# A change to a kernel

A Trainium2 kernel in raw Bass. Each change is traced through the code before it is run; then its result is given, and at the end why.

## The inputs

From the reference program:

~~~python
D_MODEL = 1024
BATCH = 1
SEQ = 512
DEPTH = 2
CHUNK = 64
Q_BLOCK = 128
EPS = 1e-6
MLA_HEADS = 6
MLA_Q_RANK = 256
MLA_KV_RANK = 128
MLA_NOPE = 64
MLA_ROPE = 32
MLA_V = 64
ROPE_THETA = 10000.0
DIFF_HEADS = 6
DIFF_QK = 32
DIFF_V = 2 * DIFF_QK
CH_HEADS = 4
CH_HD = 64
CH_LEFT = 8
CH_BAND = (CH_LEFT + 1) * CHUNK
REL_MAX = 256
N_REL = REL_MAX + CHUNK
MLA_WIDTH = MLA_HEADS * MLA_V
DIFF_WIDTH = DIFF_HEADS * DIFF_V
CH_WIDTH = CH_HEADS * CH_HD
MIX_WIDTH = MLA_WIDTH + DIFF_WIDTH + CH_WIDTH
IN_MLA = MLA_Q_RANK + MLA_KV_RANK + MLA_ROPE
IN_DIFF = 2 * DIFF_HEADS * 2 * DIFF_QK + DIFF_HEADS * DIFF_V
IN_CH = 3 * CH_WIDTH
IN_WIDTH = IN_MLA + IN_DIFF + IN_CH
D_FF = 2816
CONV_W = 3
HEAD_DIM = 64
ROT_DIM = HEAD_DIM // 4
ROPE_THETA_2 = 500000.0
A_Q_HEADS = 8
A_KV_HEADS = 2
A_WINDOW = 128
B_GROUPS = ((128, 1), (512, 4), (2048, 16))
N_B_GROUPS = 3
B_HEADS_PER_GROUP = 4
D_FF_2 = 4 * D_MODEL
PLE_DIM = 256
N_BRANCHES = 2
LN_EPS = 1e-5
B_W = B_HEADS * HEAD_DIM
def setup_inputs(seed=0):
    out = dict(first_inputs(seed))
    for name, value in second_inputs(seed + 1).items():
        if name != "x":
            out[name + "_2"] = value
    return out
def setup_inputs(seed=0):
    import zlib
    import numpy as np
    out = dict(_drawn_inputs(seed))
    spreads = {}
    factors = {'attn_norm': 3.848,
     'mla_q_norm': 8.0,
     'mla_kv_norm': 5.795,
     'diff_norm': 24.944,
     'mla_out_norm': 23.451,
     'chunk_out_norm': 26.044,
     'ffn_norm': 7.211,
     'ffn_conv_b': 6.729,
     'final_norm': 82.061,
     'b_gate_2': 114.825,
     'a_sink_2': 200.0,
     'b_ple_gate_2': 5.865}
    for name, (base, spread) in spreads.items():
        noise = np.random.default_rng([zlib.crc32(name.encode()), seed]).standard_normal(out[name].shape)
        drawn = base * np.exp(spread * noise) if base else spread * noise
        out[name] = __import__('jax').numpy.asarray(drawn.astype(out[name].dtype))
    for name, factor in factors.items():
        out[name] = (out[name] * factor).astype(out[name].dtype)
    return out
~~~

## The kernel

This version passes the check below. Parts that the changes do not touch are left out, as marked.

~~~python
import math
from contextlib import ExitStack
import numpy as np
import concourse.bass as bass
from concourse import mybir
F32 = mybir.dt.float32
F32R = mybir.dt.float32r
I32 = mybir.dt.int32
U8 = mybir.dt.uint8
ALU = mybir.AluOpType
ACT = mybir.ActivationFunctionType
AX = mybir.AxisListType
P = 128
S = 512
NTB = S // P
D = 1024
NC_ = D // P
# ... lines 18 to 24 left out
DIFF_H, DIFF_QK, DIFF_V = 6, 32, 64
CH_H, CH_HD, CHUNK, REL_MAX = 4, 64, 64, 256
# ... lines 27 to 32 left out
FF2_GROUPS = 4
# ... lines 34 to 52 left out
K2 = dict(wa=0, w0=384, w1=768, w2=896, cos=1024, sin=1536, sel=2048)
N_K2 = 2304
BANK = []
# ... lines 56 to 58 left out
USE = [BANK[:_i].count(BANK[_i]) for _i in range(len(BANK))]
class Seq:
    def __init__(self):
        self.unit = self.tile = self.part = self.vgrp = self.chunk = self.val = self.sq = self.norm = 0
# ... lines 63 to 74 left out
def build(nc, xt, weights, cols, k1, k2, relb, pos_row, pos_col, pt, out):
    ctx = ExitStack()
    with ctx:
        sem = lambda n: ctx.enter_context(nc.semaphore(n))
# ... lines 79 to 97 left out
        sq = [place(f"sq{i}", [P, S], F32, take(KB2)) for i in range(4)]
        rx = place("rx", [P, S], F32, take(KB2))
        tmp = [place(f"tmp{i}", [P, S], F32, take(KB2)) for i in range(3)]
# ... lines 101 to 107 left out
        bias = place("bias", [P, CH_H, S], F32, tab_at)
# ... lines 109 to 118 left out
        def carve(at, limit):
            pos = [at]
            def f(name, shape, dtype=F32):
                n = (4 * int(np.prod(shape[1:])) + 31) // 32 * 32
# ... lines 123 to 137 left out
        m_at = cm_at + 3 * KB2
        alibi = {}
        for b in range(2):
            two = [place(f"alibi{b}_{i}", [P, 1280], F32, m_at + i * 5120) for i in range(2)]
            last_one = place(f"alibi{b}_last", [P, 1280], F32, buf_at[b] + 8 * KB2)
# ... lines 143 to 149 stand in the diff
            c_ = carve(buf_at[b], buf_at[b] + 16 * KB2)
            mq[b] = [c_(f"mq{b}_{h}", [P, S]) for h in range(MLA_H)]
            mk[b] = [c_(f"mk{b}_{h}", [P, S]) for h in range(MLA_H)]
            cq[b] = [c_(f"cq{b}_{i}", [P, S]) for i in range(2)]
            ck[b] = [c_(f"ck{b}_{i}", [P, S]) for i in range(2)]
# ... lines 155 to 173 left out
        gate_s += [O2m(f"gate_o{i}", [P, S]) for i in range(4)]
        assert len(gate_s) == 2 * NC_
        O2p = carve(own_at, own_at + own)
        praw = O2p("praw", [P, 2, S])
        phi = O2p("phi", [P, 2, S], F32R)
# ... lines 179 to 184 stand in the diff
        rinv = lambda s: small[:, 48 + s % 16:49 + s % 16]
        esk = lambda s: small[:, 64 + s % 16:65 + s % 16]
        var = small[:, 80:112].rearrange("p (t w) -> p t w", w=8)
        sdv = small[:, 112:144].rearrange("p (t w) -> p t w", w=8)
        rst = small[:, 144:176].rearrange("p (t w) -> p t w", w=8)
# ... lines 190 to 196 left out
        def pcol(name, layer, j):
            c = COL[name, layer] + j
            if c < N_COLS:
                return col[:, c:c + 1]
            c += N_K2 - N_COLS
            return kc2[:, c:c + 1]
# ... lines 203 to 207 left out
        d_free = [sem(f"d_free{i}") for i in range(4)]
# ... lines 209 to 214 left out
        x_ready = sem("x_ready")
        val_ready = sem("val_ready")
        hi_ready = sem("hi_ready")
        lo_ready = sem("lo_ready")
        sq_ready = sem("sq_ready")
        sq_used = sem("sq_used")
        sum_done = sem("sum_done")
        x_summed = sem("x_summed")
# ... lines 223 to 229 left out
        act_step = sem("act_step")
        tab_ready = sem("tab_ready")
        tab_act = sem("tab_act")
        rope_done = sem("rope_done")
# ... lines 234 to 244 left out
        row_done = sem("row_done")
        row_ready = sem("row_ready")
        gate_ready = sem("gate_ready")
        wexp_in = sem("wexp_in")
        wexp = sem("wexp")
# ... lines 250 to 255 stand in the diff
                for qb in range(NTB):
                    n = P * (qb + 1)
                    maps = []
                    for m in range(2):
                        r = slice(64 * (h % 2) + 32 * m, 64 * (h % 2) + 32 * m + 32)
# ... lines 261 to 263 left out
                    slope = float(np.float32(2.0) ** np.float32(-8.0 * (h + 1) / DIFF_H))
                    ts.append(Task(maps, n, "diff", DIFF_QK ** -0.5, [vd[:, kb, h * 64:h * 64 + 64] for kb in range(qb + 1)],
                                   64 * (h % 2), dq[h // 2], qb, h % 2 == 0 and qb == 0, h % 2 == 1 and qb == NTB - 1,
                                   add=alibi[a][h][:, off:off + n], coef=-slope / DIFF_QK ** -0.5,
                                   alibi=DIFF_H * l + h + 1))
            for h in range(CH_H):
                for qb in range(NTB):
                    n = P * (qb + 1)
                    r = slice(64 * (h % 2), 64 * (h % 2) + 64)
                    ts.append(Task([(cq[b][h // 2][r, qb * P:(qb + 1) * P], ck[b][h // 2][r, 0:n])], n, "norm", CH_HD ** -0.5,
                                   [vc[:, kb, h * 64:h * 64 + 64] for kb in range(qb + 1)],
                                   64 * (h % 2), cq[b][h // 2], qb, h % 2 == 0 and qb == 0, h % 2 == 1 and qb == NTB - 1,
                                   add=bias[:, h, S - n:S]))
            for h in range(MLA_H):
                for qb in range(NTB):
                    n = P * (qb + 1)
                    ts.append(Task([(mq[b][h][0:MLA_QK, qb * P:(qb + 1) * P], mk[b][h][0:MLA_QK, 0:n])], n, "norm", MLA_QK ** -0.5,
                                   [vm[:, kb, h * 64:h * 64 + 64] for kb in range(qb + 1)],
                                   64 * (h % 2), mq[b][h - h % 2], qb, h % 2 == 0 and qb == 0, h % 2 == 1 and qb == NTB - 1,
                                   add=kc1[:, S - n:S]))
            return ts
        def tasks_2(l):
            ts = []
            for h in range(A_QH):
                for qb in range(NTB):
# ... lines 289 to 292 left out
                    ts.append(Task([(aq[h // 2][r, qb * P:(qb + 1) * P], ak[0 if kv == h % 2 else 1][r, k0 * P:k1_ * P])],
                                   n, "sink", HD ** -0.5, [v2[:, kb, kv * 64:kv * 64 + 64] for kb in range(k0, k1_)],
                                   64 * (h % 2), aq[h // 2], qb, h % 2 == 0 and qb == 0, h % 2 == 1 and qb == NTB - 1,
                                   add=kc2[:, K2["wa"] + off:K2["wa"] + off + n], sink=pcol("sink", l, h)))
            for g in range(B_G):
                for h in range(B_HG):
                    for qb in range(NTB):
# ... lines 300 to 306 left out
                        ts.append(Task([(bq[c][r, qb * P:(qb + 1) * P], bk[c][r, k0 * P:k1_ * P])], n, "raw", HD ** -0.5,
                                       [v2[:, kb, vo:vo + 64] for kb in range(k0, k1_)],
                                       64 * (h % 2), bq[c], qb, h % 2 == 0 and qb == 0, h % 2 == 1 and qb == NTB - 1,
                                       add=kc2[:, at:at + n], m=mb[:, g, qb, h:h + 1], d=db[:, g, qb, h:h + 1], g=g,
# ... lines 311 to 332 left out
        WBANK = (4, 5, 6, 7, 0, 1)
# ... lines 334 to 369 left out
        def _(pe):
            q = Seq()
            def product(out_ap, w, xx, first, last, need):
                if need is not None:
                    pe.wait_ge(lo_ready, need)
# ... lines 375 to 377 left out
            def tile(slot, bank, off, step, m, src, kcs, need, wait_unit=None, wait_free=None):
                if wait_unit is not None:
                    pe.wait_ge(w_split, wait_unit)
                if wait_free is not None:
                    pe.wait_ge(d_free[bank], wait_free)
# ... lines 383 to 388 left out
            def dense(n, src, nk, need=None, between=None):
                if need is not None and n > 1:
                    for j in range(2):
                        pe.wait_ge(w_split, q.unit + j + 1)
                        if USE[q.tile + j]:
                            pe.wait_ge(d_free[BANK[q.tile + j]], USE[q.tile + j])
                    for kc in range(nk):
                        if between and kc == between[0]:
                            between[1]()
                        pe.wait_ge(lo_ready, need + kc + 1)
# ... lines 399 to 411 left out
                def four(i, js):
                    for j in js:
                        free = USE[t0 + j]
                        tile((u0 + j) % 4, BANK[t0 + j], 0, P, P, src, kcs, need, i * 4 + (u0 + j + 1),
                             (i + free) if t0 >= 4 else (free if free else None)).then_inc(w_used, 1)
# ... lines 417 to 533 left out
            for l in range(L):
                a, b = in_buf[l], 1 - in_buf[l]
                A, B = (hi[a], lo[a]), (hi[b], lo[b])
# ... lines 537 to 548 left out
                def fill(it):
                    bank, slot = BANK[q.tile], q.unit % 4
# ... lines 551 to 589 left out
                    elif it == AT_READY:
# ... lines 591 to 594 left out
                        for b_ in (2, 3):
                            pe.wait_ge(d_free[b_], q.freed(b_))
                    elif it == AT_DIFF:
                        pe.wait_ge(d_free[bank], USE[q.tile])
                        pe.wait_ge(sq_ready, q.sq + 3)
# ... lines 600 to 603 left out
                        last.then_inc(sq_used, 3)
                        q.sq += 3
                        q.tile += 1
                    elif it == AT_CH:
                        pe.wait_ge(d_free[bank], USE[q.tile])
                        q.sq += 2
                        pe.wait_ge(sq_used, q.sq)
# ... lines 611 to 615 left out
                    elif it in (AT_OUT, AT_OUT2):
                        if it == AT_OUT:
                            pe.wait_ge(rs_ready, q.norm + 2)
                        for c in ((None, 0), (1, 2))[it == AT_OUT2]:
                            pe.wait_ge(d_free[BANK[q.tile]], USE[q.tile])
# ... lines 621 to 636 left out
                pe.wait_ge(sq_used, q.sq)
# ... lines 638 to 661 left out
            A, B = (hi[0], lo[0]), (hi[1], lo[1])
            M = (ohi, olo)
            def layer_norm():
                q.mu += NC_ - 1
                pe.wait_ge(x_summed, q.mu)
# ... lines 667 to 671 left out
                pe.wait_ge(sq_used, q.sq)
# ... lines 673 to 676 left out
            for l in range(L):
# ... lines 678 to 683 left out
                pe.wait_ge(rope_done, L * 7 + 17 * l + 5)
# ... lines 685 to 687 left out
                for k, src in enumerate((mb, db)):
                    for g in range(B_G):
                        bank = WBANK[3 * k + g]
# ... lines 691 to 697 left out
                for pair in range(2):
                    for g in range(B_G):
                        bank = WBANK[3 * pair + g]
# ... lines 701 to 704 left out
                pe.wait_ge(lo_ready, oneed + 6)
                for c in range(NC_):
                    tile(q.unit % 4, BANK[q.tile], 0, P, P, M, range(4), None, q.unit + 1, USE[q.tile]).then_inc(part_done, 1)
                    q.tile += 1
                    tile(q.unit % 4, BANK[q.tile], 4 * P, P, P, M, (4, 5), None, q.unit + 1, USE[q.tile]).then_inc(w_used, 1)
# ... lines 710 to 724 left out
                for r in range(2):
                    dense(4, A, NC_)
                    for j in range(4):
                        tile(q.unit % 4, BANK[q.tile], j * P, 4 * P, P, (phi, plo), (0, 1), pneed, q.unit + 1,
                             USE[q.tile]).then_inc(w_used if j == 3 else part_done, 1)
# ... lines 730 to 734 left out
        def _(dve):
# ... lines 736 to 738 left out
            def link(ins):
                step[0] += 1
                ins.then_inc(dve_step, 1)
                dve.wait_ge(dve_step, step[0])
            def tile_ready(last=True):
                if last:
                    dve.wait_ge(w_used, q.unit + 1)
                    q.unit += 1
                else:
                    dve.wait_ge(part_done, q.part + 1)
                    q.part += 1
            def free():
                b = d_free[BANK[q.tile]]
                q.tile += 1
                return b
            def low(src, dst, i):
                dve.wait_ge(hi_ready, q.chunk + 1)
                V.tensor_tensor(dst[1][:, i, :], src, dst[0][:, i, :].bitcast(F32), ALU.subtract).then_inc(lo_ready, 1)
                q.chunk += 1
            def produce(n, val, dst, at=0, where=None):
                where = where or (lambda i, k: tmp[k % 2][:, :])
                v0 = q.val
                for i in range(n + 1):
                    if i < n:
                        if i >= 2:
                            dve.wait_ge(lo_ready, q.chunk)
                        val(i, where(i, v0 + i)).then_inc(val_ready, 1)
# ... lines 766 to 784 stand in the diff
                    dve.wait_ge(hi_ready, q.chunk + 1)
                    V.scalar_tensor_tensor(out=dst[1][:, c, :], in0=x[:, c, :], scalar=gain(c), in1=dst[0][:, c, :].bitcast(F32),
                                           op0=ALU.mult, op1=ALU.subtract).then_inc(lo_ready, 1)
                    q.chunk += 1
                for c in range(NC_):
                    add_square(c)
            def factors(ranges, n_cols, eps, n_chunks, times=None):
                if n_chunks:
                    q.sq += n_chunks
                    dve.wait_ge(sq_used, q.sq)
# ... lines 795 to 797 left out
                for k, (c0, c1, n) in enumerate(ranges):
                    ins = V.tensor_scalar(var[:, :, c0:c1], ps[:, 4:8, c0:c1], 1.0 / n, eps, ALU.mult, ALU.add)
# ... lines 800 to 811 left out
            def attention(ts, slots, lam=None, side=None):
                n = len(ts)
                for it in range(n + 3):
                    if it < n:
                        t, pb = ts[it], slots(it)[0]
                        for m in range(len(t.maps)):
# ... lines 818 to 826 left out
                            V.tensor_tensor_reduce(out=p_ap, in0=s_ap, in1=t.more["add"], scale=1.0, scalar=-3.0e38,
                                                   op0=ALU.add, op1=ALU.max, accum_out=m_ap).then_inc(s_free, 1)
# ... lines 829 to 834 left out
                    if 1 <= it <= n:
# ... lines 836 to 840 left out
                        if t.kind == "diff":
# ... lines 842 to 845 left out
                            V.scalar_tensor_tensor(out=p0, in0=pb[(s + 1) % 6][:, 0:t.n], scalar=rinv(s + 1), in1=p0,
                                                   op0=ALU.mult, op1=ALU.add).then_inc(p_ready, 1)
# ... lines 848 to 858 left out
            swap8 = list(range(8, 16)) + list(range(8)) + list(range(16, 32))
# ... lines 860 to 890 left out
            def rope_96(t):
                if q.rope:
                    dve.wait_ge(rope_done, q.rope)
# ... lines 894 to 897 left out
                V.tensor_tensor(t[R, :], t[R, :], tmp[2][R, :], ALU.add).then_inc(rope_done, 1)
            def residual():
                for c in range(NC_):
                    tile_ready()
                    V.tensor_tensor(x[:, c, :], x[:, c, :], ps[:, BANK[q.tile], :], ALU.add).then_inc(free(), 1)
            kr = tmp[1]
            for l in range(L):
                a, b = in_buf[l], 1 - in_buf[l]
                A, B = (hi[a], lo[a]), (hi[b], lo[b])
# ... lines 907 to 915 left out
                V.reduce_sum(lamt[:, 0:2], tmp[2][:, 0:64].rearrange("p (a d) -> p a d", a=2), axis=AX.X).then_inc(tab_ready, 1)
                q.bca += 1
                dve.wait_ge(r_ready, l * 2 + 1)
                for i in range(6):
                    tile_ready()
                    scaled((dq + dk)[i][:, :], BANK[q.tile]).then_inc(free(), 1)
# ... lines 922 to 932 left out
                def side(it):
                    if it - 1 in FULL_END:
# ... lines 935 to 937 left out
                        scaled((cc + [kr] + cq[b] + ck[b])[i][r, :], BANK[q.tile], r).then_inc(free(), 1)
                        if i == 4:
                            dve.wait_ge(d_free[BANK[q.tile - 2]], USE[q.tile - 2] + 1)
                            rope_96(kr)
                    elif it == AT_STATS + 1:
                        q.sq += 3
                        dve.wait_ge(sq_used, q.sq)
                        sums = ps[:, BANK[q.tile], 0:8].rearrange("p (t w) -> p t w", w=2)
                        V.tensor_scalar(var[:, :, 0:1], sums[:, :, 0:1], 1.0 / 256, EPS, ALU.mult, ALU.add).then_inc(var_ready, 1)
                        V.tensor_scalar(var[:, :, 1:2], sums[:, :, 1:2], 1.0 / 128, EPS, ALU.mult, ALU.add).then_inc(free(), 1)
# ... lines 948 to 952 left out
                    elif it == AT_SPREAD + 1:
                        dve.wait_ge(bc_ready, q.norm)
                        for i in range(3):
                            gain = pcol("q_norm", l, i) if i < 2 else pcol("kv_norm", l, 0)
                            V.scalar_tensor_tensor(out=mval[i][:, :], in0=cc[i][:, :], scalar=gain, in1=ps[:, BANK[q.tile], :],
                                                   op0=ALU.mult, op1=ALU.mult).then_inc(free() if i else bc_used, 1)
                    elif it == AT_SPREAD + 3:
                        for i in range(3):
                            low(mval[i][:, :], (mhi, mlo), i)
                    elif AT_Q + 2 <= it < AT_Q + 2 + MLA_H:
                        t4 = q.tile
                        dve.wait_ge(d_free[BANK[t4]], USE[t4] + 1)
                        q.tile += 1
                        rope_96(mq[b][it - AT_Q - 2])
                        if it == AT_Q + 1 + MLA_H:
                            q.unit += 3
                            q.part += 4 + 3 + 3
                            q.tile += 3 + 4
# ... lines 971 to 981 stand in the diff
                        sums = ps[:, BANK[q.tile], 0:24].rearrange("p (t w) -> p t w", w=6)
                        V.tensor_scalar(var[:, :, 2:8], sums, 1.0 / 64, EPS, ALU.mult, ALU.add).then_inc(free(), 1)
                        sums = ps[:, BANK[q.tile], 0:4].rearrange("p (t w) -> p t w", w=1)
                        V.tensor_scalar(var[:, :, 1:2], sums, 1.0 / 256, EPS, ALU.mult, ALU.add).then_inc(free(), 1)
# ... lines 986 to 993 left out
                    elif it in (AT_OUT + 1, AT_OUT2 + 1):
                        dve.wait_ge(bc_ready, q.norm - (it == AT_OUT + 1))
                        for i in ((3, 4, 0), (1, 2))[it == AT_OUT2 + 1]:
                            V.scalar_tensor_tensor(out=outs[i][:, :], in0=outs[i][:, :], scalar=gains[i], in1=ps[:, BANK[q.tile], :],
                                                   op0=ALU.mult, op1=ALU.mult).then_inc(bc_used if i == 3 else free(), 1)
                outs = dq + cq[b] + [mq[b][0], mq[b][2], mq[b][4]]
# ... lines 1000 to 1006 stand in the diff
                    low(outs[i][:, :], A, i)
                dve.wait_ge(bc_ready, q.norm)
                def oval(i, o):
                    return V.scalar_tensor_tensor(out=o, in0=outs[5 + i][:, :], scalar=gains[5 + i], in1=ps[:, 4, :],
                                                  op0=ALU.mult, op1=ALU.mult)
                produce(3, oval, A, 5)
                for k in range(2):
                    link(V.memset(hb[k][:, 0:2], 0.0))
                residual()
                prep(lambda c: pcol("ffn_norm", l, c), B)
# ... lines 1017 to 1019 left out
                for g in FF1_GROUPS:
                    for c in range(g):
                        fc = ff + c
                        cw = lambda tap, j: pcol("conv", l, tap * 44 + j)
                        for k in range(2):
                            tile_ready()
                            scaled(hb[k][:, 2:S + 2], BANK[q.tile]).then_inc(free(), 1)
                        for k in range(2):
# ... lines 1028 to 1044 stand in the diff
                add_square(c)
            factors([(0, 1, D)], 1, EPS, 0)
            dve.wait_ge(bc_ready, q.norm)
            produce(NC_, lambda c, o: V.scalar_tensor_tensor(out=o, in0=x[:, c, :], scalar=pcol("final", 0, c), in1=ps[:, 4, :],
                                                             op0=ALU.mult, op1=ALU.mult),
                    (hi[0], lo[0]), where=lambda i, k: x[:, i, :])
            A, B = (hi[0], lo[0]), (hi[1], lo[1])
            cos2, sin2 = kc2[:, K2["cos"]:K2["cos"] + S], kc2[:, K2["sin"]:K2["sin"] + S]
            def layer_norm(l, which, last):
                g_, b_ = f"ln{which}_g", f"ln{which}_b"
# ... lines 1055 to 1059 left out
                for c in range(NC_):
                    V.tensor_tensor(x[:, c, :], x[:, c, :], ps[:, 3, :], ALU.add).then_inc(x_ready, 1)
                    q.x += 1
                    if c:
                        add_square(c - 1)
                add_square(NC_ - 1)
                factors([(0, 1, D)], 1, LN_EPS, 0)
                dve.wait_ge(bc_ready, q.norm)
                v0 = q.val
                for i in range(NC_ + 1):
                    if i < NC_:
                        if i >= 2:
                            dve.wait_ge(*((o_done, i - 1) if last else (lo_ready, q.chunk)))
                        V.scalar_tensor_tensor(out=tmp[(v0 + i) % 2][:, :], in0=x[:, i, :], scalar=pcol(g_, l, i),
                                               in1=ps[:, 4, :], op0=ALU.mult, op1=ALU.mult).then_inc(val_ready, 1)
                        q.val += 1
                    if i and not last:
                        dve.wait_ge(hi_ready, q.chunk + 1)
                        V.scalar_tensor_tensor(out=A[1][:, i - 1, :], in0=tmp[(v0 + i - 1) % 2][:, :], scalar=pcol(b_, l, i - 1),
                                               in1=A[0][:, i - 1, :].bitcast(F32), op0=ALU.add, op1=ALU.subtract).then_inc(lo_ready, 1)
                        q.chunk += 1
            dve.wait_ge(aux_in, 64 + 16 * L)
            for l in range(L):
                def rope_tile(dst, r):
                    tile_ready()
# ... lines 1085 to 1099 stand in the diff
                def dilated(it):
                    for j in range(N_ROPE):
                        if FILL_END[j] + 1 == it:
                            rope_tile((bq, bk)[j % 2][j // 2], B_RES[j // 4])
                attention(TASKS["2", l], slots_2, side=dilated)
                q.tile += N_GATE + N_CHAIN
                q.unit += N_GATE + N_CHAIN
                for c in range(4):
                    low(aq[c][:, :], (ohi, olo), c)
# ... lines 1109 to 1111 left out
                link(V.tensor_tensor(rowt[H4, :], m_[0][H4, :], m_[1][H4, :], ALU.max))
                link(V.tensor_tensor(rowt[H4, :], rowt[H4, :], m_[2][H4, :], ALU.max))
                for g in range(B_G):
                    V.tensor_tensor(m_[g][H4, :], m_[g][H4, :], rowt[H4, :], ALU.subtract).then_inc(wexp_in, 1)
                for g in range(B_G):
                    dve.wait_ge(wexp, 3 * l + g + 1)
                    link(V.tensor_tensor(d_[g][H4, :], d_[g][H4, :], m_[g][H4, :], ALU.mult))
                link(V.tensor_tensor(d_[0][H4, :], d_[0][H4, :], d_[1][H4, :], ALU.add))
                link(V.tensor_tensor(d_[0][H4, :], d_[0][H4, :], d_[2][H4, :], ALU.add))
# ... lines 1121 to 1123 left out
                for pair in range(2):
                    for g in range(B_G):
                        dve.wait_ge(wbc, 6 * l + 3 * pair + g + 1)
                        bank = WBANK[3 * pair + g]
# ... lines 1128 to 1130 left out
                    V.tensor_tensor(tmp[pair][:, :], bq[pair][:, :], bq[4 + pair][:, :], ALU.add).then_inc(val_ready, 1)
                for pair in range(2):
                    low(tmp[pair][:, :], (ohi, olo), 4 + pair)
                q.val += 2
                for c in range(NC_):
                    dve.wait_ge(lo_ready, q.chunk - 1)
                    o = tmp[q.val % 2]
                    for k in range(2):
                        dve.wait_ge(gate_ready, 2 * NC_ * l + 2 * c + k + 1)
                        tile_ready(last=(k == 1))
                        V.tensor_tensor((o, tmp[2])[k][:, :], gate_s[2 * c + k][:, :], ps[:, BANK[q.tile], :],
                                        ALU.mult).then_inc(free(), 1)
                    for k in (2, 1):
                        dve.wait_ge(d_free[BANK[q.tile - k]], USE[q.tile - k] + 1)
                    V.tensor_tensor(o[:, :], o[:, :], tmp[2][:, :], ALU.add).then_inc(val_ready, 1)
                    q.val += 1
                    low(o[:, :], B, c)
                for c in range(NC_):
                    tile_ready()
                    V.scalar_tensor_tensor(out=x[:, c, :], in0=x[:, c, :], scalar=ALPHA, in1=ps[:, BANK[q.tile], :],
                                           op0=ALU.mult, op1=ALU.add).then_inc(free(), 1)
                    dve.wait_ge(d_free[BANK[q.tile - 1]], USE[q.tile - 1] + 1)
                    add_x(c)
# ... lines 1154 to 1167 stand in the diff
                                               in1=ps[:, BANK[q.tile], :], op0=ALU.mult, op1=ALU.add).then_inc(free(), 1)
                dve.wait_ge(aux_in, 64 + 16 * (L + 1) + 16 * l)
                for c in range(2):
                    low(praw[:, c, :], (phi, plo), c)
                for r in range(2):
                    q.tile += 4
                    q.unit += 4
                    for j in range(4):
                        dve.wait_ge(d_free[BANK[q.tile - 4]], USE[q.tile - 4] + 1)
# ... lines 1177 to 1185 stand in the diff
                layer_norm(l, 2, l == L - 1)
        @block.scalar
        def _(act):
            q = Seq()
            A_ = nc.scalar.activation
# ... lines 1191 to 1195 left out
            act.dma_start(bias[:, 0:2, :], relb[0][:, 0:2, :]).then_inc(aux_in, 16)
            act.dma_start(bias[:, 2:4, :], relb[0][:, 2:4, :]).then_inc(aux_in, 16)
            def high(src, dst, i, **kw):
                A_(dst[0][:, i, :], src, ACT.Identity if kw else ACT.Copy, **kw).then_inc(hi_ready, 1)
            def split_high(n, dst, at=0, where=None):
                where = where or (lambda i, k: tmp[k % 2][:, :])
                for i in range(n):
                    q.val += 1
                    act.wait_ge(val_ready, q.val)
                    high(where(i, q.val - 1), dst, at + i)
            def square(src):
                if q.sq >= 4:
                    act.wait_ge(sq_used, q.sq - 3)
                A_(sq[q.sq % 4][:, :], src, ACT.Square).then_inc(sq_ready, 1)
                q.sq += 1
            def x_written(c):
                t = q.tile - NC_ + c
                act.wait_ge(d_free[BANK[t]], USE[t] + 1)
            def prep(gain, dst, ready=True):
                for c in range(NC_):
# ... lines 1216 to 1219 left out
                    A_(dst[0][:, c, :], x[:, c, :], ACT.Copy, scale=gain(c)).then_inc(hi_ready, 1)
                for c in range(NC_):
                    square(x[:, c, :])
            def root(n_cols):
                q.var += 1
                act.wait_ge(var_ready, q.var)
                A_(sdv[:, :, 0:n_cols], var[:, :, 0:n_cols], ACT.Sqrt).then_inc(sd_ready, 1)
            def tile_ready(last=True):
                if last:
                    act.wait_ge(w_used, q.unit + 1)
                    q.unit += 1
                else:
                    act.wait_ge(part_done, q.part + 1)
                    q.part += 1
            def free():
                b = d_free[BANK[q.tile]]
                q.tile += 1
                return b
            def take_values(dst, n_units, n, at, scale=None):
                q.unit += n_units
                act.wait_ge(w_used, q.unit)
                for tb in range(NTB):
                    kw = {"scale": rstx[:, tb:tb + 1]} if scale else {}
                    A_(dst[:, tb, at:at + n], ps[:, 4 + tb, 0:n], ACT.Copy, **kw).then_inc(v_free, 1)
            def attention(ts, slots, side=None):
                n = len(ts)
                for it in range(n + 3):
# ... lines 1247 to 1257 left out
                    if 0 <= it - 2 < n:
# ... lines 1259 to 1262 left out
                        A_(slots(it - 2)[1][t.id % 2][:, 0:t.n], ps[:, T_BANK[t.id % 2], 0:t.n], ACT.Copy).then_inc(pt_ready, 1)
                    if 0 <= it - 3 < n and ts[it - 3].last:
# ... lines 1265 to 1272 left out
                        else:
                            A_(t.oc[:, :], src, ACT.Copy).then_inc(o_free, 1)
# ... lines 1275 to 1282 left out
            for l in range(L):
                a, b = in_buf[l], 1 - in_buf[l]
                A, B = (hi[a], lo[a]), (hi[b], lo[b])
# ... lines 1286 to 1290 left out
                A_(rx[:, :], ps[:, 4, :], ACT.Copy).then_inc(r_ready, 1)
                tabs += 2
                act.wait_ge(tab_ready, tabs)
                A_(lamt[:, 2:4], lamt[:, 0:2], ACT.Exp).then_inc(tab_act, 1)
                if l == 0:
                    for qb in range(NTB):
# ... lines 1297 to 1299 left out
                        A_(dist[:, off:off + n], dist[:, off:off + n], ACT.Abs).then_inc(tab_act, 1)
                    tabs += 1
                    act.wait_ge(tab_ready, tabs)
                    A_(sin1[R, :], sin1[R, :], ACT.Sin).then_inc(tab_act, 1)
                    A_(cos1[R, :], cos1[R, :], ACT.Sin).then_inc(tab_act, 1)
# ... lines 1305 to 1313 left out
                def side(it):
                    if it % 4 == 2 and it < 4 * DIFF_H - 4:
                        slope_times_distance(it // 4 + 1)
                    if it == FULL_END[2] + 2:
                        for i in range(3):
                            act.wait_ge(d_free[BANK[q.tile + i]], USE[q.tile + i] + 1)
                            square(cc[i][:, :])
                        q.tile += 8
                    elif it == AT_STATS + 1:
                        act.wait_ge(d_free[BANK[q.tile]], USE[q.tile] + 1)
                        root(2)
                        q.tile += 1
                    elif it == AT_SPREAD + 2:
# ... lines 1327 to 1329 left out
                        for i in (1, 2):
                            act.wait_ge(d_free[BANK[q.tile]], USE[q.tile] + 1)
# ... lines 1332 to 1334 left out
                    elif AT_Q + 1 <= it < AT_Q + 1 + MLA_H:
                        h = it - AT_Q - 1
                        tile_ready(last=(h % 3 == 2))
                        A_(mq[b][h][0:MLA_QK, :], ps[0:MLA_QK, BANK[q.tile], :], ACT.Copy).then_inc(free(), 1)
                    elif AT_K + 1 <= it < AT_K + 4:
# ... lines 1340 to 1342 left out
                        A_(mk[b][2 * p2 + 1][0:64, :], ps[64:128, BANK[q.tile], :], ACT.Copy).then_inc(free(), 1)
                    elif AT_V + 1 <= it < AT_V + 1 + NTB:
                        tb = it - AT_V - 1
                        tile_ready(last=(tb == NTB - 1))
                        A_(vm[:, tb, :], ps[:, BANK[q.tile], 0:384], ACT.Copy).then_inc(free(), 1)
                        if tb == 0:
                            act.wait_ge(rope_done, 7 * l + 1)
                        for h in range(2 * tb, min(2 * tb + 2, MLA_H)):
                            A_(mk[b][h][R, :], kr[R, :], ACT.Copy).then_inc(kcopy, 1)
# ... lines 1352 to 1359 left out
                    elif it == AT_CH + 1:
                        q.tile += 2
                        act.wait_ge(d_free[BANK[q.tile - 1]], USE[q.tile - 1] + 1)
                        A_(sdv[:, :, 1:8], var[:, :, 1:8], ACT.Sqrt).then_inc(sd_ready, 1)
# ... lines 1364 to 1373 left out
                if l + 1 < L:
                    act.dma_start(bias[:, :, :], relb[l + 1]).then_inc(aux_in, 16)
                else:
                    act.dma_start(kc2[:, :], k2).then_inc(aux_in, 16)
                act.wait_ge(o_free, q.o)
                square(mq[b][4][:, :])
                for b_ in (2, 3):
                    act.wait_ge(d_free[b_], q.freed(b_))
                for i in range(5):
                    high((dq + cq[b])[i][:, :], A, i)
# ... lines 1384 to 1386 left out
                split_high(3, A, 5)
                q.tile += 8
                q.unit += 8
                prep(lambda c: pcol("ffn_norm", l, c), B)
# ... lines 1391 to 1393 left out
                A_(rx[:, :], ps[:, 4, :], ACT.Copy).then_inc(r_ready, 1)
                ff = 0
                for g in FF1_GROUPS:
                    for c in range(g):
                        fc = ff + c
                        for k in range(2):
                            j = fc + 22 * k
# ... lines 1401 to 1412 stand in the diff
            for c in range(NC_):
                x_written(c)
                square(x[:, c, :])
            root(1)
            q.norm += 1
            split_high(NC_, (hi[0], lo[0]), where=lambda i, k: x[:, i, :])
            A, B = (hi[0], lo[0]), (hi[1], lo[1])
            def layer_norm(l, which, last):
                b_ = f"ln{which}_b"
                for c in range(NC_):
                    q.x += 1
                    act.wait_ge(x_ready, q.x)
                    square(x[:, c, :])
                root(1)
                for c in range(NC_):
                    q.val += 1
                    act.wait_ge(val_ready, q.val)
                    src = tmp[(q.val - 1) % 2][:, :]
                    ins = A_(x[:, c, :], src, ACT.Identity, bias=pcol(b_, l, c))
# ... lines 1432 to 1435 left out
            for l in range(L):
                q.tile += 5
                q.unit += 5
                act.wait_ge(rope_done, 7 * L + 17 * l + 5)
                A_(ak[1][0:64, :], ak[0][64:128, :], ACT.Copy).then_inc(kcopy, 1)
                A_(ak[1][64:128, :], ak[0][0:64, :], ACT.Copy).then_inc(kcopy, 1)
# ... lines 1442 to 1445 left out
                def gate(j):
                    tile_ready()
                    A_(gate_s[j][:, :], ps[:, BANK[q.tile], :], ACT.Identity,
                       bias=pcol("b_gate", l, 8 * (j % 2) + j // 2)).then_inc(free(), 1)
# ... lines 1450 to 1454 left out
                for k in range(2):
                    for g in range(B_G):
                        act.wait_ge(row_done, 6 * l + 3 * k + g + 1)
                        dst, src = bk[3 * k + g][0:4, :], ps[0:4, WBANK[3 * k + g], :]
                        r = B_RES[g]
                        if g:
                            dst, src = dst.rearrange("p (i r) -> p r i", r=r), src.rearrange("p (r i) -> p r i", r=r)
                        A_(dst, src, ACT.Copy).then_inc(row_ready, 1)
# ... lines 1463 to 1465 left out
                for g in range(B_G):
                    act.wait_ge(wexp_in, 3 * l + g + 1)
                    A_(bk[g][0:4, :], bk[g][0:4, :], ACT.Exp, scale=HD ** -0.5).then_inc(wexp, 1)
                for j in range(N_GATE, 2 * NC_):
                    gate(j)
                for pair in range(2):
                    q.val += 1
                    act.wait_ge(val_ready, q.val)
                    high(tmp[pair][:, :], (ohi, olo), 4 + pair)
                for b in (2, 3):
                    act.wait_ge(d_free[b], q.freed(b))
                for c in range(NC_):
                    for k in range(2):
                        gs = gate_s[2 * c + k]
                        A_(gs[:, :], gs[:, :], ACT.Sigmoid).then_inc(gate_ready, 1)
# ... lines 1481 to 1483 left out
                    split_high(1, B, c)
                q.tile += 8
                q.unit += 8
                layer_norm(l, 1, False)
                act.dma_start(praw[:, :, :], pt[l]).then_inc(aux_in, 16)
# ... lines 1489 to 1496 stand in the diff
                for c in range(2):
                    high(praw[:, c, :], (phi, plo), c)
                for r in range(2):
                    for j in range(4):
                        tile_ready()
                        if r:
                            act.wait_ge(x_ready, q.x + j + 1)
                        A_(sq[j][:, :], ps[:, BANK[q.tile], :], ACT.Sigmoid, bias=pcol("b_ple", l, 4 * r + j)).then_inc(free(), 1)
# ... lines 1505 to 1509 left out
def weight_stream(a):
    units = []
    def unit(*parts):
        u = np.zeros((P, UNIT), np.float32)
# ... lines 1514 to 1589 left out
def constants():
    p, c = np.arange(P)[:, None], np.arange(S)[None]
    k1 = np.zeros((P, N_K1), np.float32)
    k1[:, 0:S] = np.where((c >= 384 + CHUNK) & (p < CHUNK), NEG, 0.0)
    k1[:, K1["ident"]:K1["ident"] + P] = np.eye(P)
# ... lines 1595 to 1598 left out
    inv = np.float32(10000.0) ** (-np.arange(half, dtype=np.float32) / np.float32(half))
    k1[64:96, K1["inv"]] = np.tile(inv, 2)
    k1[64:80, K1["sign"]] = -1
    k1[80:96, K1["sign"]] = 1
    k2 = np.zeros((P, N_K2), np.float32)
    c3 = np.arange(384)[None] - P
    k2[:, K2["wa"]:K2["wa"] + 384] = np.where(abs(p - c3) > 128, NEG, 0.0)
    k2[:, K2["w0"]:K2["w0"] + 384] = np.where(abs(p - c3) > 64, NEG, 0.0)
    c1 = np.arange(P)[None]
    k2[:, K2["w1"]:K2["w1"] + P] = np.where(abs(p - c1) > 64, NEG, 0.0)
    k2[:, K2["w2"]:K2["w2"] + P] = np.where((p - c1) % (B_DIL[2] // B_RES[2]) != 0, NEG, 0.0)
    inv = np.float32(500000.0) ** (-np.arange(0, 16, 2, dtype=np.float32) / np.float32(16))
    ang = (np.arange(S, dtype=np.float32)[:, None] * inv[None]).astype(np.float32)
    cos, sin = np.cos(ang.astype(np.float64)).T, np.sin(ang.astype(np.float64)).T
# ... lines 1613 to 1619 stand in the diff
            k2[2 * pair + h, at:at + 64] = 1
    return k1, k2
def kernel(**inputs):
    import concourse.bacc as bacc
    from concourse.bass_utils import run_bass_kernel_spmd
    a = {k: np.asarray(v) for k, v in inputs.items()}
    k1, k2 = constants()
    cols = parameter_columns(a)
    rel = np.clip(np.arange(P)[:, None] + 384 - np.arange(S)[None], -(CHUNK - 1), REL_MAX) + CHUNK - 1
    arrays = {
        "xt": np.ascontiguousarray(a["x"][0].T),
# ... lines 1631 to 1633 left out
        "k2": np.concatenate([k2, cols[:, N_COLS:]], axis=1),
        "relb": np.ascontiguousarray(a["chunk_rel_bias"][:, :, rel].transpose(0, 2, 1, 3)),
        "pos_row": np.ascontiguousarray(np.broadcast_to(a["positions"].reshape(1, S), (P, S))),
        "pos_col": np.ascontiguousarray(a["positions"].reshape(NTB, P).T),
        "pt": np.ascontiguousarray(a["p_2"][:, 0].transpose(0, 2, 1).reshape(L, 2, P, S).transpose(0, 2, 1, 3)),
# ... lines 1639 to 1645 left out
~~~

## The check

Each version is built for the chip and then run in the instruction-level simulator with its race detector on. The run must end, and the outputs must be finite and agree with the reference within bounds. A version can fail by a data race, a semaphore race, a deadlock, NaN or inf, wrong values, a read of memory that it has not written, or a refusal by the build. The simulator fills memory that was never written with NaN and refuses most reads of bytes that still belong to an earlier tile. The race detector takes semaphore waits and drains, with what follows from them, as order. Queue order serves between TensorE's matmuls and transposes, except in the row-tile case below; on another engine it does not order a compute instruction's write after an earlier compute instruction's read, whatever the distance. It also counts as data races, when nothing orders them, two engines on one PSUM bank and 32-partition quadrant, reads included; two matmuls from different row tiles of one tiling mode into one bank and quadrant; and two Pool instructions in which different Q7 cores both read or both write the same 16 partitions, the cores being counted from each operand's start partition. A wait on an engine's compute instruction covers its earlier compute instructions. Most reads of SBUF or PSUM bytes last written under another tensor's name are refused, padding included.

## Change 1, to the kernel above

~~~diff
--- before.py
+++ after.py
@@ -143,7 +143,6 @@
             alibi[b] = [two[h % 2] for h in range(DIFF_H - 1)] + [last_one]
         O1f = carve(own_at, own_at + own)
         hb = [O1f(f"hb{i}", [P, S + 2]) for i in range(2)]
-        cv = [O1f(f"cv{i}", [P, S]) for i in range(2)]
         gt = O1f("gt", [P, S])
         mq, mk, cq, ck, pr, pT = {}, {}, {}, {}, {}, {}
         for b in range(2):
@@ -179,6 +178,9 @@
         plo = O2p("plo", [P, 2, S], F32R)
         ps = ctx.enter_context(nc.psum_tensor("ps", [P, 8, 512], F32))
         S_BANK, T_BANK, O_BANK = (4, 5, 6), (7, 0), 1
+        cv = [ps[:, 4 + i, :] for i in range(2)]
+        fv = [ps[:, 6 + i, :] for i in range(2)]
+        acc = ps[:, 7, :]
         mx = lambda s: small[:, s % 16:s % 16 + 1]
         ngm = lambda s: small[:, 16 + s % 16:17 + s % 16]
         rsum = lambda s: small[:, 32 + s % 16:33 + s % 16]
@@ -250,6 +252,7 @@
         wrow = sem("wrow")
         wbc = sem("wbc")
         o_done = sem("o_done")
+        relu_done = sem("relu_done")
         def tasks_1(b, l):
             ts = []
             for h in range(DIFF_H):
@@ -766,19 +769,21 @@
                         q.val += 1
                     if i:
                         low(where(i - 1, v0 + i - 1), dst, at + i - 1)
-            def add_square(c):
+            def add_square(c, n=NC_):
                 q.sq += 1
                 dve.wait_ge(sq_ready, q.sq)
+                to, so_far = (rx[:, :] if n < NC_ or c == n - 1 else acc), (rx[:, :] if n < NC_ else acc)
                 if c == 1:
-                    V.tensor_tensor(rx[:, :], sq[(q.sq - 2) % 4][:, :], sq[(q.sq - 1) % 4][:, :], ALU.add).then_inc(sq_used, 2)
+                    V.tensor_tensor(to, sq[(q.sq - 2) % 4][:, :], sq[(q.sq - 1) % 4][:, :], ALU.add).then_inc(sq_used, 2)
                 elif c > 1:
                     dve.wait_ge(sq_used, q.sq - 1)
-                    V.tensor_tensor(rx[:, :], rx[:, :], sq[(q.sq - 1) % 4][:, :], ALU.add).then_inc(sq_used, 1)
+                    V.tensor_tensor(to, so_far, sq[(q.sq - 1) % 4][:, :], ALU.add).then_inc(sq_used, 1)
             def add_x(c):
                 if c:
                     if c > 1:
                         dve.wait_ge(x_summed, q.mu)
-                    V.tensor_tensor(rx[:, :], x[:, 0, :] if c == 1 else rx[:, :], x[:, c, :], ALU.add).then_inc(x_summed, 1)
+                    V.tensor_tensor(rx[:, :] if c == NC_ - 1 else acc, x[:, 0, :] if c == 1 else acc, x[:, c, :],
+                                    ALU.add).then_inc(x_summed, 1)
                     q.mu += 1
             def prep(gain, dst):
                 for c in range(NC_):
@@ -971,11 +976,11 @@
                     elif it == AT_CH - 1:
                         q.sq += 3
                         dve.wait_ge(sq_used, q.sq)
-                        add_square(0)
-                        add_square(1)
+                        add_square(0, 2)
+                        add_square(1, 2)
                     elif it == AT_MLA[1] + 1:
-                        add_square(0)
-                        add_square(1)
+                        add_square(0, 3)
+                        add_square(1, 3)
                     elif it == AT_CH + 1:
                         q.sums += 1
                         dve.wait_ge(sum_done, q.sums)
@@ -1000,7 +1005,7 @@
                 gains = ([pcol("diff_norm", l, i) for i in range(3)] + [pcol("ch_out", l, i) for i in range(2)]
                          + [pcol("mla_out", l, i) for i in range(3)])
                 attention(TASKS["1", l], slots_1(l), lamt[:, 4:5], side)
-                add_square(2)
+                add_square(2, 3)
                 low(outs[0][:, :], A, 0)
                 factors([(0, 1, 384)], 1, EPS, 0)
                 for i in range(1, 5):
@@ -1028,17 +1033,17 @@
                             q.aux += 1
                             dve.wait_ge(act_step, q.aux)
                             j = fc + 22 * k
-                            link(V.scalar_tensor_tensor(out=cv[k][:, :], in0=hb[k][:, 1:S + 1], scalar=cw(1, j), in1=cv[k][:, :],
+                            link(V.scalar_tensor_tensor(out=cv[k], in0=hb[k][:, 1:S + 1], scalar=cw(1, j), in1=cv[k],
                                                         op0=ALU.mult, op1=ALU.add))
-                            V.scalar_tensor_tensor(out=cv[k][:, :], in0=hb[k][:, 0:S], scalar=cw(0, j), in1=cv[k][:, :],
+                            V.scalar_tensor_tensor(out=cv[k], in0=hb[k][:, 0:S], scalar=cw(0, j), in1=cv[k],
                                                    op0=ALU.mult, op1=ALU.add).then_inc(tab_ready, 1)
                         q.aux += 1
                         dve.wait_ge(act_step, q.aux)
-                        o = tmp[q.val % 2]
+                        o = fv[q.val % 2]
                         dve.wait_ge(lo_ready, q.chunk - 1)
-                        V.tensor_tensor(o[:, :], gt[:, :], cv[0][:, :], ALU.mult).then_inc(val_ready, 1)
+                        V.tensor_tensor(o, gt[:, :], cv[0], ALU.mult).then_inc(val_ready, 1)
                         q.val += 1
-                        low(o[:, :], A, c)
+                        low(o, A, c)
                     ff += g
                     residual()
             for c in range(NC_):
@@ -1085,15 +1090,14 @@
                     bank = BANK[q.tile]
                     dve.wait_ge(rope_done, q.rope)
                     q.rope += 1
-                    link(V.stream_shuffle(tmp[0][:, :], ps[:, bank, :], swap8))
-                    V.tensor_tensor(tmp[1][:, :], ps[:, bank, :], cos2, ALU.mult).then_inc(free(), 1)
-                    link(V.tensor_tensor(tmp[0][:, :], tmp[0][:, :], sin2, ALU.mult))
-                    if r == 1:
-                        V.tensor_tensor(dst[:, :], tmp[1][:, :], tmp[0][:, :], ALU.add).then_inc(rope_done, 1)
-                    else:
-                        v = lambda t: t[:, :].rearrange("p (i r) -> p i r", r=r)
-                        V.tensor_tensor(dst[:, :].rearrange("p (r i) -> p i r", r=r), v(tmp[1]), v(tmp[0]),
-                                        ALU.add).then_inc(rope_done, 1)
+                    link(V.tensor_tensor(tmp[0][:, :], ps[:, bank, :], sin2, ALU.mult))
+                    V.tensor_tensor(tmp[2][:, :], ps[:, bank, :], cos2, ALU.mult).then_inc(free(), 1)
+                    link(V.stream_shuffle(tmp[1][:, :], tmp[0][:, :], swap8))
+                    to, a_, b_ = dst[:, :], tmp[2][:, :], tmp[1][:, :]
+                    if r > 1:
+                        to = to.rearrange("p (r i) -> p i r", r=r)
+                        a_, b_ = (v.rearrange("p (i r) -> p i r", r=r) for v in (a_, b_))
+                    V.tensor_tensor(to, a_, b_, ALU.add).then_inc(rope_done, 1)
                 for dst in aq + ak[0:1]:
                     rope_tile(dst, 1)
                 q.unit += 8
@@ -1154,14 +1158,13 @@
                 layer_norm(l, 1, False)
                 for g in range(FF2_GROUPS):
                     for c in range(8):
-                        dve.wait_ge(d_free[BANK[q.tile]], USE[q.tile] + 1)
-                        q.tile += 1
-                        q.unit += 1
-                        o = tmp[q.val % 2]
-                        dve.wait_ge(lo_ready, q.chunk - 1)
-                        V.tensor_tensor(o[:, :], sq[c % 4][:, :], sq[c % 4][:, :], ALU.mult).then_inc(val_ready, 1)
-                        q.val += 1
-                        low(o[:, :], B, c)
+                        tile_ready()
+                        o, bank = fv[c % 2], BANK[q.tile]
+                        dve.wait_ge(relu_done, 8 * (FF2_GROUPS * l + g) + c + 1)
+                        V.scalar_tensor_tensor(out=o, in0=ps[:, bank, :], scalar=0.0, in1=sq[c % 4][:, :],
+                                               op0=ALU.max, op1=ALU.mult).then_inc(free(), 1)
+                        dve.wait_ge(d_free[bank], USE[q.tile - 1] + 1)
+                        low(o, B, c)
                     for c in range(NC_):
                         tile_ready()
                         V.scalar_tensor_tensor(out=x[:, c, :], in0=x[:, c, :], scalar=ALPHA if g == 0 else 1.0,
@@ -1177,9 +1180,9 @@
                         tile_ready(last=(j == 3))
                         bank = BANK[q.tile]
                         dve.wait_ge(x_ready, q.x)
-                        V.tensor_tensor(tmp[2][:, :], sq[j][:, :], ps[:, bank, :], ALU.mult).then_inc(free(), 1)
+                        V.tensor_tensor(cv[0], sq[j][:, :], ps[:, bank, :], ALU.mult).then_inc(free(), 1)
                         dve.wait_ge(d_free[bank], USE[q.tile - 1] + 1)
-                        V.tensor_tensor(x[:, 4 * r + j, :], x[:, 4 * r + j, :], tmp[2][:, :], ALU.add).then_inc(x_ready, 1)
+                        V.tensor_tensor(x[:, 4 * r + j, :], x[:, 4 * r + j, :], cv[0], ALU.add).then_inc(x_ready, 1)
                         q.x += 1
                         dve.wait_ge(x_ready, q.x)
                         add_x(4 * r + j)
@@ -1401,12 +1404,12 @@
                             act.wait_ge(d_free[BANK[q.tile]], USE[q.tile] + 1)
                             q.tile += 1
                             q.unit += 1
-                            A_(cv[k][:, :], hb[k][:, 2:S + 2], ACT.Identity, bias=pcol("conv", l, 3 * 44 + j),
+                            A_(cv[k], hb[k][:, 2:S + 2], ACT.Identity, bias=pcol("conv", l, 3 * 44 + j),
                                scale=pcol("conv", l, 2 * 44 + j)).then_inc(act_step, 1)
                         tabs += 2
                         act.wait_ge(tab_ready, tabs)
-                        A_(gt[:, :], cv[1][:, :], ACT.Silu).then_inc(act_step, 1)
-                        split_high(1, A, c)
+                        A_(gt[:, :], cv[1], ACT.Silu).then_inc(act_step, 1)
+                        split_high(1, A, c, where=lambda i, k: fv[k % 2])
                     ff += g
                     q.tile += 8
                     q.unit += 8
@@ -1489,8 +1492,10 @@
                 for g in range(FF2_GROUPS):
                     for c in range(8):
                         tile_ready()
-                        A_(sq[c % 4][:, :], ps[:, BANK[q.tile], :], ACT.Relu).then_inc(free(), 1)
-                        split_high(1, B, c)
+                        A_(sq[c % 4][:, :], ps[:, BANK[q.tile], :], ACT.Relu).then_inc(relu_done, 1)
+                        act.wait_ge(d_free[BANK[q.tile]], USE[q.tile] + 1)
+                        q.tile += 1
+                        high(fv[c % 2], B, c)
                     q.tile += 8
                     q.unit += 8
                 act.wait_ge(aux_in, 64 + 16 * (L + 1) + 16 * l)
@@ -1613,7 +1618,7 @@
     k2[:, K2["cos"]:K2["cos"] + S] = 1
     for b in (0, 64):
         k2[b:b + 16, K2["cos"]:K2["cos"] + S] = np.concatenate([cos, cos])
-        k2[b:b + 16, K2["sin"]:K2["sin"] + S] = np.concatenate([-sin, sin])
+        k2[b:b + 16, K2["sin"]:K2["sin"] + S] = np.concatenate([sin, -sin])
     for pair in range(2):
         for h in range(2):
             at = K2["sel"] + pair * P + h * 64
~~~

### Trace

1. Hunks in order.
 - `cv` leaves SBUF, so `gt` moves to a lower address in the `own` region.
 - `cv` = PSUM banks 4, 5. `fv` = banks 6, 7. `acc` = bank 7.
 - New semaphore `relu_done`.
 - `add_square` and `add_x`: partial sums in `acc`, the last one in `rx`; new argument `n`.
 - Attention side calls pass n=2 or n=3.
 - FF1 on DVE and ACT: `cv`, `fv` in place of the SBUF tiles.
 - `rope_tile`: sine multiply before the shuffle; `tmp[2]` holds the cosine product.
 - FF2: DVE reads the matmul bank itself, ACT signals `relu_done`, `val_ready` drops out.
 - PLE loop: the product goes to `cv[0]`.
 - `k2` sine rows change sign.

2. Do dense tiles share banks 4 to 7? `d_free = [sem(f"d_free{i}") for i in range(4)]` is indexed by `d_free[BANK[q.tile]]`, so BANK holds 0 to 3 only. Banks 4 to 7 serve attention scores and transposes, values, norm sums, broadcasts and WBANK. Each new use must fall between those phases.

3. Operand legality. The Trainium skill's PSUM page allows a VectorE instruction one PSUM tensor input and wants 4-byte writes.
 - `acc` + `sq`, `acc` + `x`, `hb` with `cv[k]`, `gt` with `cv[0]`, `fv` minus `hi`, `ps` bank with `sq`, and `x` with `cv[0]` each have one PSUM input, all fp32.
 - No Pool or DMA instruction touches them. Each view is [128, 512], one bank.

4. `add_square`, n=8.
 - c=1 writes `acc` from two squares. c=2..6 wait `sq_used, q.sq - 1` and rewrite `acc`. c=7 reads `acc` and writes `rx`.
 - The increments stay 2, 1, ..., 1, so counts are unchanged. PE's `pe.wait_ge(sq_used, q.sq)` still covers the `rx` write before sums are put in banks 4 to 7.
 - With n=2 or 3, `to` and `so_far` are `rx`, as attention needs, since bank 7 is then T_BANK. Calls (0,2),(1,2),(0,3),(1,3),(2,3) match.

5. Does the first `acc` write meet an earlier access to bank 7?
 - In FF1's prep, bank 7 last held transposes, then sums read by `factors`; the projection through `lo_ready`, PE, `d_free` and `sq_ready` lies between.
 - At layer l=1, the last `fv` read is `low`, whose `lo_ready` feeds PE, the residual and then ACT's square.
 - In `layer_norm`, the last `add_x` increments `x_summed`, PE waits for it, and the mean in bank 3 is what x then adds. The squares follow `x_ready` from those adds, so the write of `acc` at c=1 follows the read by `add_x(7)`. Closed.

6. `add_x`: c=1 writes `acc`; c=2..6 wait `x_summed, q.mu`; c=7 writes `rx`. Seven increments match PE's `q.mu += NC_ - 1`. In the output projection, bank 7 was last used by WBANK[3], whose combined values PE consumes before these tiles exist.

7. FF1, one c.
 - ACT writes bank 4, then bank 5, each with `act_step`. DVE waits for each, and its two updates are joined by `link`. While DVE works on bank 4, ACT writes only bank 5.
 - ACT waits `tab_ready, tabs` (both updates) and reads bank 5 for Silu. DVE waits `act_step`, reads bank 4 and writes `fv[q.val % 2]`.
 - ACT's `split_high` waits `val_ready` and reads `fv[k % 2]` with k = q.val - 1, the same bank. `low` waits `hi_ready`.
 - May ACT write bank 4 for c+1 early? `split_high` already waited for the product that read `cv[0]`, which itself waited for Silu. Closed.
 - At c+2, `dve.wait_ge(lo_ready, q.chunk - 1)` covers `low(c)` before bank 6 or 7 is rewritten.
 - At c=0, bank 4 held the broadcast that ACT copied to `rx`. Presumably `scaled` uses it after `r_ready` (its body is left out); the wait on `d_free` from `scaled` then orders it.

8. `gt` at its new address: ACT writes the whole [128, 512] with Silu before DVE reads it, so no old name's bytes are read. The space shrinks by two 2 KiB tiles.

9. Rope values.
 - Formerly, row p<8 got -sin times row p+8, and row p+8 got +sin times row p.
 - Now `tmp[0]` row p<8 is sin times x[p] and row p+8 is -sin times x[p+8]. After swap8, row p<8 holds -sin·x[p+8] and row p+8 holds sin·x[p]. Same values. Rows 16 to 31 and the odd quadrants have sin 0.

10. Rope order.
 - The linked sine product precedes the shuffle. The cosine product frees the bank and follows the other bank read on DVE, so its increment covers both.
 - The linked shuffle's wait covers the earlier cosine product, so `tmp[2]` is ready for the final add.
 - The next tile waits `rope_done, q.rope`, so the add has read `tmp[1]` and `tmp[2]`. `tmp[2]` has its own `take(KB2)`. Attention lines 829 to 858 are partly left out; none printed uses `tmp[2]` there.
 - The generator that rebinds `a_, b_` takes its tuple at once, so both views are right.

11. FF2, g=0.
 - c=0: PE raises `w_used`; ACT reads the bank into `sq[0]` and raises `relu_done` to 1; DVE waits 1 and computes max(ps,0)·sq = relu². No two engines are in that bank at once.
 - `free()` advances q.tile, so `USE[q.tile - 1] + 1` names this tile. ACT waits for the same count, then reads bank 6. `low` waits `hi_ready`.
 - The last trip at l=1, g=3, c=7 waits 8·7+8 = 64, the 64th increment.

12. The removed wait `lo_ready, q.chunk - 1`: may the write of `fv[0]` at c=2 precede `low(0)`? At c=1, DVE waits `d_free` of its own product, which was issued after `low(0)`; that wait covers `low(0)`. `low(0)` itself waited for ACT's read. c=3 and later follow the same pattern.

13. Counters in FF2. `sq[c % 4]` is rewritten by ACT four tiles later, after ACT's wait on the product that read it. DVE and ACT both drop 32 `q.val` steps per layer, so values and parity stay matched. `tile_ready` adds the same one unit as before. The `d_free` increment moves from ACT to DVE, and PE's next write to that bank waits for it, so one increment meets each value. PE's bank release needs only ACT and DVE work already queued: no cycle.

14. Group change: chunk c of B is rewritten after `w_used` from a PE instruction queued behind the previous group's second product. ACT and DVE both wait on it.

15. PLE: `cv[0]` in bank 4 is written, `d_free` waited for, read into x, and `x_ready, q.x` waited for before the next write. `add_x` uses bank 7. ACT stays in banks 0 to 3 here. The last `fv[1]` accesses precede the FF2 residual.

16. Weighing. No fault was found. The riskiest access is the reuse of `fv[c % 2]` in FF2 with its old wait gone; `dve.wait_ge(d_free[bank], USE[q.tile - 1] + 1)` closes it. The remaining doubt lies in left-out PE norm lines and attention bodies. The forecast is a pass.

Verdict before the run: it passes the check (chance of passing: 86 in 100).

### Result

The version passed the check. It also gave the right result on a Trainium2 chip.

## Why change 1 passed

A near version deadlocked:

~~~text
DeadlockException: Deadlock detected!
simulate(): machine quiescent with 65 timeline(s) still parked — deadlock:
  core 0 I-10386: parked on SemWait { wait: SyncWait { sync_type: semaphore, id: 128, ant_name: Some("lo_ready"), wait_mode: sem_ge_imm, wait_value: Some(163), wait_reg: None }, receive_overhead_ns: 29 }
  core 0 I-104
~~~

From that version to this one:

~~~diff
--- before.py
+++ after.py
@@ -1160,10 +1160,9 @@
                     for c in range(8):
                         tile_ready()
-                        o, bank = fv[q.val % 2], BANK[q.tile]
+                        o, bank = fv[c % 2], BANK[q.tile]
                         dve.wait_ge(relu_done, 8 * (FF2_GROUPS * l + g) + c + 1)
                         V.scalar_tensor_tensor(out=o, in0=ps[:, bank, :], scalar=0.0, in1=sq[c % 4][:, :],
                                                op0=ALU.max, op1=ALU.mult).then_inc(free(), 1)
                         dve.wait_ge(d_free[bank], USE[q.tile - 1] + 1)
-                        q.val += 1
                         low(o, B, c)
                     for c in range(NC_):
@@ -1497,6 +1496,5 @@
                         act.wait_ge(d_free[BANK[q.tile]], USE[q.tile] + 1)
                         q.tile += 1
-                        q.val += 1
-                        high(fv[(q.val - 1) % 2], B, c)
+                        high(fv[c % 2], B, c)
                     q.tile += 8
                     q.unit += 8
~~~

The change removes every `val_ready` increment from FF2, because the product now signals through `free()`. The place most easily broken is the count behind `act.wait_ge(val_ready, q.val)`. ACT's next such wait is in `layer_norm(l, 2, ...)`, after 32 FF2 chunks.

In the passing version neither engine advances `q.val` in FF2. `o, bank = fv[c % 2], BANK[q.tile]` and `high(fv[c % 2], B, c)` pick the bank from `c`, so the count still equals the increments made.

The near version kept `q.val += 1` on both engines with no increment behind it. ACT then asks for 32 increments too many. DVE raises `val_ready` for only two values before waiting on `hi_ready`, which ACT would have raised; `lo_ready` stops.

The message parks on `lo_ready` 163. Taking one normalised-input pass of 8 chunks per layer in left-out lines, the first program gives 2·49 + 8 = 106; layer 0 of the second adds 14, 8, 32 and 2, making 162. So 163 is the first chunk of the norm after FF2; the parked waiter is likely PE.

Reuse of `fv` needs no `val_ready`: ACT waits `d_free` for the product, and DVE's wait on the next product covers the earlier `low`. The deciding rule comes from the code: a wait's count may advance only with an increment.

The trace in hindsight. The forecast was right. Step 13 decided it: both engines drop 32 `q.val` steps per layer along with the increments, which is exactly what the near version failed to do. Steps 11 and 12 close the order on the matmul bank and on `fv` in FF2.



Step 7 rested on a guess about `scaled` ("Presumably"). Steps 5 and 10 leaned on left-out norm and attention lines, and step 14 on PE queue lines partly left out. The pass settles these for the simulated schedule, and the chip gave the right result.

To carry over. When a change drops a semaphore's increments from a loop but keeps the counter that later waits use, check that the counter's advances went too, on every engine that keeps a copy, and recount the next wait after the loop.
